# A change to a kernel

A Trainium2 kernel in Tile. Each change is traced through the code before it is run; then its result is given, and at the end why.

## The inputs

From the reference program:

~~~python
D_MODEL = 1024
BATCH = 1
SEQ = 512
DEPTH = 2
GRID_W = 64
CTX_LEN = 256
CONV_W = 1024
CONV_K = 3
N_HEADS = 8
N_KV_HEADS = 2
HEAD_DIM = 128
GROUP = N_HEADS // N_KV_HEADS
Q_BLOCK = 128
ROPE_THETA = 10000.0
ROPE_AXIS_DIM = HEAD_DIM // 2
ROPE_PAIRS = ROPE_AXIS_DIM // 2
ATTN_SCALE = HEAD_DIM ** -0.5
GLA_HEADS = 4
GLA_DK = D_MODEL // 2
GLA_DV = D_MODEL
GLA_DKH = GLA_DK // GLA_HEADS
GLA_DVH = GLA_DV // GLA_HEADS
GLA_RANK = 16
GLA_TAU = 16.0
GLA_CHUNK = 64
N_BRANCH = 3
EPS = 1e-6
IN_SPLITS = (CONV_W, CONV_W, CONV_W, CONV_W,
             N_HEADS * HEAD_DIM, N_KV_HEADS * HEAD_DIM, N_KV_HEADS * HEAD_DIM,
             N_HEADS * HEAD_DIM,
             GLA_DK, GLA_DK, GLA_DV, GLA_RANK, GLA_RANK, GLA_DV,
             N_BRANCH * D_MODEL)
IN_WIDTH = sum(IN_SPLITS)
kernel_name = "hybrid_conv_gqa_gla_prefix_dit"
_drawn_inputs = setup_inputs
def setup_inputs(seed: int = 0) -> dict:
    key = jax.random.key(seed)
    ks = jax.random.split(key, 24)
    n = jax.random.normal
    f32 = jnp.float32
    return {
        "x": n(ks[0], (BATCH, SEQ, D_MODEL), f32),
        "c": n(ks[1], (BATCH, D_MODEL), f32),
        "ctx": n(ks[2], (BATCH, CTX_LEN, D_MODEL), f32),
        "c_ctx": n(ks[3], (D_MODEL,), f32),
        "w_ada": n(ks[4], (DEPTH, D_MODEL, 3 * D_MODEL), f32) * D_MODEL ** -0.5,
        "b_ada": 0.02 * n(ks[5], (DEPTH, 3 * D_MODEL), f32),
        "g_pre": 1.0 + 0.02 * n(ks[6], (DEPTH, D_MODEL), f32),
        "g_post": 1.0 + 0.02 * n(ks[7], (DEPTH, D_MODEL), f32),
        "w_in": n(ks[8], (DEPTH, D_MODEL, IN_WIDTH), f32) * D_MODEL ** -0.5,
        "conv_w": n(ks[9], (DEPTH, CONV_K, CONV_W), f32) * CONV_K ** -0.5,
        "q_norm_g": 1.0 + 0.02 * n(ks[10], (DEPTH, HEAD_DIM), f32),
        "k_norm_g": 1.0 + 0.02 * n(ks[11], (DEPTH, HEAD_DIM), f32),
        "w_decay_fwd": n(ks[12], (DEPTH, GLA_RANK, GLA_DK), f32) * GLA_RANK ** -0.5,
        "b_decay_fwd": 0.01 * n(ks[13], (DEPTH, GLA_DK), f32),
        "w_decay_bwd": n(ks[14], (DEPTH, GLA_RANK, GLA_DK), f32) * GLA_RANK ** -0.5,
        "b_decay_bwd": 0.01 * n(ks[15], (DEPTH, GLA_DK), f32),
        "gla_norm_g": 1.0 + 0.02 * n(ks[16], (DEPTH, GLA_DVH), f32),
        "w_br_conv": n(ks[17], (DEPTH, CONV_W, D_MODEL), f32) * CONV_W ** -0.5,
        "w_br_attn": n(ks[18], (DEPTH, N_HEADS * HEAD_DIM, D_MODEL), f32) * (N_HEADS * HEAD_DIM) ** -0.5,
        "w_br_gla": n(ks[19], (DEPTH, GLA_DV, D_MODEL), f32) * GLA_DV ** -0.5,
        "b_gate": 0.02 * n(ks[20], (DEPTH, N_BRANCH * D_MODEL), f32),
        "w_out": n(ks[21], (DEPTH, D_MODEL, D_MODEL), f32) * D_MODEL ** -0.5,
    }
def setup_inputs(seed=0):
    import zlib
    import numpy as np
    out = dict(_drawn_inputs(seed))
    spreads = {}
    factors = {'g_post': 3.634,
     'q_norm_g': 8.0,
     'k_norm_g': 8.0,
     'b_decay_fwd': 8.0,
     'b_decay_bwd': 8.0,
     'gla_norm_g': 8.0,
     'b_gate': 8.0}
    for name, (base, spread) in spreads.items():
        noise = np.random.default_rng([zlib.crc32(name.encode()), seed]).standard_normal(out[name].shape)
        drawn = base * np.exp(spread * noise) if base else spread * noise
        out[name] = __import__('jax').numpy.asarray(drawn.astype(out[name].dtype))
    for name, factor in factors.items():
        out[name] = (out[name] * factor).astype(out[name].dtype)
    return out
~~~

## The kernel

This version passes the check below. Parts that the changes do not touch are left out, as marked.

~~~python
from contextlib import ExitStack
import numpy as np
import concourse.bass as bass
import concourse.tile as tile
from concourse import mybir
from concourse._compat import with_exitstack
F32 = mybir.dt.float32
F32R = mybir.dt.float32r
BF16 = mybir.dt.bfloat16
U8 = mybir.dt.uint8
AF = mybir.ActivationFunctionType
ALU = mybir.AluOpType
AX = mybir.AxisListType
P = 128
D = 1024
NK = D // P
NLAT, NCTX = 512, 256
NT = NLAT + NCTX
DEPTH = 2
HD = 128
# ... lines 21 to 24 left out
O_Q, O_K, O_V, O_ZA = 4096, 5120, 5376, 5632
O_GQ, O_GK, O_GV, O_RF, O_ZG, O_MG = 6656, 7168, 7680, 8704, 8736, 9760
V_PRE, V_ADA, V_GATE, V_CONV, V_DF, V_DB, V_GN, V_N = 0, 8, 24, 48, 72, 76, 80, 82
PARTS = ((0, 0), (0, 1), (1, 0))
# ... lines 29 to 35 stand in the diff
    "q_ctx": (2400, 1500), "q": (1500, 1500), "q_rope": (2500, 2500), "q_rot": (2500, 2500), "q_tr0": (5000, 5000),
    "q_tr1": (1500, 1950), "values": (1000, 1000), "weights": (1500, 1500), "scores": (2000, 2500),
    "g_r": (1920, 2400), "g_q": (1500, 1500), "g_parts": (0, 0), "g_decays": (1000, 1000), "g_k": (1500, 1500),
# ... lines 39 to 43 left out
class Unit:
    def __init__(self, load, prep=None, ring="raw", out="hl", ns=1460.0):
        self.load, self.prep, self.ring, self.out, self.ns = load, prep, ring, out, ns
# ... lines 47 to 53 stand in the diff
def weave(main, side):
    total, want = sum(s.cost for s in main), sum(s.lat for s in side)
    scale = total / max(want, 1e-9)
    out, i, done, need = [], 0, 0.0, 0.0
    for s in side:
        need += s.lat * scale
        while i < len(main) and done + 1e-6 < need:
            done += main[i].cost
            out.append(main[i])
            i += 1
        out.append(s)
    return out + main[i:]
@with_exitstack
def trunk(ctx, tc, T, out):
# ... lines 68 to 70 left out
    dram = ctx.enter_context(tc.tile_pool(name="dram", bufs=1, space=bass.MemoryType.DRAM))
    ctx.enter_context(tc.manual_schedule())
    def H(dt=F32, name="h"):
        return pool.tile([P, NT], dt, tag="H", bufs=16, name=name)
    def G(dt=F32, name="g"):
        return pool.tile([P, NT], dt, tag="G", bufs=13, name=name)
    def M(dt=F32, name="m"):
        return pool.tile([P, NT], dt, tag="M", bufs=2, name=name)
    def L(dt=F32, name="l"):
        return pool.tile([P, 512], dt, tag="L", bufs=3, name=name)
    def small(shape, name, bufs=2, dt=F32):
# ... lines 82 to 86 left out
    mm, act, dve, pl = nc.tensor.matmul, nc.scalar, nc.vector, nc.gpsimd
    load = nc.sync.dma_start
    def tt(o, a, b, op, e=dve):
        e.tensor_tensor(out=o, in0=a, in1=b, op=op)
# ... lines 91 to 96 stand in the diff
    mhalf = pool.tile([P, 1], F32, name="mhalf")
    cst = pool.tile([P, NK, 32], F32, name="cst")
    mod = pool.tile([P, 512], F32, name="mod")
    def new_raw():
        return pool.tile([P, 1024], F32, tag="raw", bufs=RAW_BUFS, name="raw")
    def tr(o, i, n=P):
        nc.tensor.transpose(o, i, ident[:n, :n])
    def rstd_of(ms, n):
        r = small([P, 12], "rstd", bufs=3)[:, :n]
        tt(r, ms, mhalf.to_broadcast([P, n]), ALU.pow, pl)
# ... lines 107 to 116 left out
    def unit(w, cols, k0, nk, split=True):
        n = nk * sum(c[1] for c in cols)
        def start(u):
            u.raw = new_raw()
            rv = u.raw[:, :n].rearrange("p (k c) -> p k c", k=nk)
            at = 0
            for c0, cw in cols:
                load(out=rv[:, :, at:at + cw], in_=w[k0 * P:(k0 + nk) * P, c0:c0 + cw].rearrange("(k p) c -> p k c", p=P))
                at += cw
# ... lines 126 to 133 stand in the diff
        return [unit(w, cols, 0, 4), unit(w, cols, 4, 4)]
    def new_h():
        return pool.tile([P, 2 * NT], F32R, tag="hT", bufs=NK, name="hT")
# ... lines 137 to 148 left out
        if kb in hTa:
# ... lines 150 to 155 left out
    def gemm_a(ps, w, src, kbs=range(NK)):
        for kb in kbs:
# ... lines 158 to 161 left out
        for kb in range(NK):
# ... lines 163 to 166 left out
    def col_steps(u, src, ntok, evac, before=None, side=False):
        st = {}
        c = (24 * (216 + (109 if ntok > NLAT else 0))) / 4
        halves = ((0, NLAT), (NLAT, NT)) if side else ((0, HN), (HN, NT))
        segs = [slice(*x) for x in halves] if ntok > NLAT else [slice(0, ntok)]
        def piece(i):
# ... lines 173 to 180 left out
            gemm_a(st["ps"], u.val, src, range(2 * i, 2 * i + 2))
# ... lines 182 to 185 left out
    def pair_units(wa, ca, wb, cb):
        raws, val = [], {}
        def start(u, w, c0):
            u.raw = new_raw()
            load(out=u.raw.rearrange("p (k c) -> p k c", k=NK), in_=w[:, c0:c0 + P].rearrange("(k p) c -> p k c", p=P))
# ... lines 191 to 202 stand in the diff
            tt(blocks(b, 0), blocks(b, 0), blocks(b, 1), ALU.add, pl)
            tt(blocks(a, 0), blocks(b, 0), blocks(a, 0), ALU.subtract, pl)
            tt(blocks(a, 1), blocks(a, 1), blocks(a, 0), ALU.subtract, pl)
# ... lines 206 to 221 stand in the diff
        u1 = Unit(lambda u: None, prep_s1, ring="none", out="s1", ns=0.0)
        ud = Unit(lambda u: None, prep_d, ring="none", ns=0.0)
        up.until, us.until = u1, ud
        ua.follows, ua.wait = us, 6000.0
        ud.follows, ud.wait = u1, 4000.0
        return up, us, ua, u1, ud, val
    def pair_steps(wa, ca, wb, cb, evac):
        up, us, ua, u1, ud, val = pair_units(wa, ca, wb, cb)
        st = {}
        qs, rest = range(NQ), range(2 * NQ, NK)
        half = lambda kb, t: [hTa[kb][:, s, t * HN:(t + 1) * HN] for s in range(2)]
        even, odd = [2 * q for q in qs], [2 * q + 1 for q in qs]
        lo, up_ = slice(0, HN), slice(HN, NT)
        def product(name, ks, xs, more=None):
            ps = psB()[:, :HN]
            todo = [(val[name](k), x) for k, x in zip(ks, xs)]
            if more is not None:
                todo += [(val[more[0]](k), half(k, more[1])) for k in rest]
# ... lines 240 to 271 left out
    def small_vectors(l, vec, start=None):
# ... lines 273 to 288 left out
            v = pool.tile([P, V_N], F32, tag="vec", bufs=2, name="vec")
# ... lines 290 to 298 left out
    def ada_unit(l, cols, kb):
        def go(u):
            raw = new_raw()
# ... lines 302 to 305 left out
    def ada_rows(l, cols, r0s):
        us = [ada_unit(l, cols, kb) for kb in range(NK)]
# ... lines 308 to 321 left out
    def to_columns(vec, k0, nk, r0s, c0, rows):
        pt = psB()
# ... lines 324 to 342 left out
        us, st = [], {}
        for k0, nk in ((0, 3), (3, 3), (6, 2)):
# ... lines 345 to 377 left out
        act.copy(out=gb[t, j], in_=pb)
# ... lines 379 to 405 left out
        act.copy(out=ht[:, 0, :], in_=hf)
# ... lines 407 to 411 left out
    def attention(l, nq, u_dram, z_d=None, z_done=()):
        w = T["w_in"][l]
        S = []
# ... lines 415 to 471 left out
        def burst_out(st, n, heads, extra=None):
            ps, tbs = st["ps"][n]
# ... lines 474 to 481 left out
        for g in range(2):
            kv, K = {}, {}
            us = units_b(w, [(O_K + g * HD, HD), (O_V + g * HD, HD)])
            def take_v(ps, tbs, K=K):
# ... lines 486 to 488 left out
                src = ps[:, :n * 256].rearrange("p (b c) -> p b c", c=256)[:, :, P:]
                hi, lo = (t[:, tbs[0] * P:(tbs[0] + n) * P].rearrange("p (b c) -> p b c", c=P) for t in K["v"])
# ... lines 491 to 502 left out
            for hp in range(2):
                h0 = g * 4 + hp * 2
# ... lines 505 to 522 left out
                def scores(n, Q=Q, K=K):
                    j, tp = n["j"], n["tp"]
                    n["pe"] = []
                    for tb in (2 * tp, 2 * tp + 1):
                        ps = psA()
                        qs = slice(tb * P, (tb + 1) * P)
                        k0 = 0 if tp < 2 else NLAT
# ... lines 530 to 532 left out
                        mx, nmx, sm, rs = (small([P, 1], s, bufs=4) for s in ("mx", "nmx", "sm", "rs"))
# ... lines 534 to 538 left out
                def weights(n, h0=h0):
                    tp = n["tp"]
                    blocks = range(6) if tp < 2 else range(4, 6)
                    k0 = blocks[0] * P
                    n["pT"] = []
                    n["U"] = L(name="uo")
                    if z_d is not None:
                        h = h0 + n["j"]
                        assert h in z_done
                        load(out=n["U"][:, 256:], in_=z_d[h * P:(h + 1) * P, tp * 256:(tp + 1) * 256])
                    for i0 in range(0, len(blocks), 3):
                        pt = psA()
                        nb = min(3, len(blocks) - i0)
                        for qi in range(2):
                            for i in range(nb):
                                kc = slice(blocks[i0 + i] * P, (blocks[i0 + i] + 1) * P)
                                tr(pt[:, i * 256 + qi * P:i * 256 + (qi + 1) * P], n["pe"][qi][0][:, kc])
                        hl = (G(F32R, name="pThi"), G(F32R, name="pTlo"))
                        sub_parts(hl[0][:, :nb * 256], hl[1][:, :nb * 256], pt[:, :nb * 256])
                        n["pT"].append(hl)
                def normal(n):
# ... lines 560 to 566 stand in the diff
                    po = psB()
                    for i, kb in enumerate(blocks):
                        for z, (a, b) in enumerate(PARTS):
                            mm(po[:, :256], lhsT=K["v"][a][:, kb * P:(kb + 1) * P],
                               rhs=n["pT"][i // 3][b][:, (i % 3) * 256:(i % 3 + 1) * 256],
                               start=(i == 0 and z == 0), stop=(i == len(blocks) - 1 and z == 2))
                    U = n["U"][:, :256]
                    if z_d is not None:
                        tt(U, po[:, :256], n["U"][:, 256:], ALU.mult)
                    else:
                        act.copy(out=U, in_=po[:, :256])
                    h = h0 + n["j"]
                    later.append(lambda: load(out=u_dram[h * P:(h + 1) * P, tp * 256:(tp + 1) * 256], in_=U))
                ns = [{"j": j, "tp": tp} for j in range(2) for tp in range(nq // 256)]
                for i in range(len(ns) + 2):
                    if i >= 2:
                        S.append(Step(lambda n=ns[i - 2], f=values: f(n), cost=2000, lat=slack("values")))
                    if 1 <= i <= len(ns):
                        S.append(Step(lambda n=ns[i - 1], f=weights: f(n), cost=1300, lat=slack("weights")))
                    if i < len(ns):
                        def sn(n=ns[i], f=scores, g_=normal):
                            f(n)
                            g_(n)
# ... lines 590 to 596 stand in the diff
        S = []
        R = {}
        def load_r(u):
            u.raw = new_raw()
            pl.memset(u.raw, 0.0)
            rv = u.raw.rearrange("p (k c) -> p k c", k=NK)
            for i in range(3):
                load(out=rv[:, :, 32 * i:32 * i + 32], in_=w[:, O_RF:O_RF + 32].rearrange("(k p) c -> p k c", p=P))
        ur = Unit(load_r, lambda u: split_unit(u, 1024, NK))
        def evac_r(ps, st):
            R["r"] = G(F32R, name="rT")
# ... lines 608 to 615 left out
        Hds = [{} for _ in range(4)]
        S.append(Step(lambda: decay_weights(0, Hds[0])))
        S += side_cols(ur, NT, evac_r, slack("g_r"))
        heads = []
        def decay_weights(h, Hd):
            raw = L(name="wdr")[:96, :256].rearrange("p (d c) -> p d c", d=2)
            pl.memset(raw, 0.0)
            for d, name in enumerate(("w_decay_fwd", "w_decay_bwd")):
                for i in range(3):
                    r0 = 32 * i + 16 * d
                    load(out=raw[r0:r0 + 16, d, :], in_=T[name][l][:, h * P:(h + 1) * P])
            Hd["wraw"] = raw
        def decay_parts(Hd):
            wd = G(F32R, name="wd")[:96, :256].rearrange("p (d c) -> p d c", d=2)
            raw = Hd["wraw"]
# ... lines 631 to 657 left out
        for h in range(4):
# ... lines 659 to 665 left out
            def v_burst(us, tbs, big, Hd=Hd):
# ... lines 667 to 671 left out
                at = 0
# ... lines 673 to 763 left out
                            dve.scalar_tensor_tensor(out=new, in0=Hd["S"][d][c], scalar=Hd["tot"][:, d, c:c + 1],
                                                     in1=ps[:, o:o + 256], op0=ALU.mult, op1=ALU.add)
                        Hd["S"][d][order[d][i + 1]] = new
            def outs(cp, Hd=Hd, v_of=v_of):
                ps = psA()
                ss = small([P, 2], "sso", bufs=3)
                for i in range(2):
                    c = 2 * cp + i
# ... lines 772 to 776 left out
                    for z, (a, b) in enumerate(terms):
                        mm(ps[:, i * 256:(i + 1) * 256], lhsT=a[:, cs], rhs=b, start=(z == 0), stop=(z == len(terms) - 1))
# ... lines 779 to 809 stand in the diff
            S += side_cols(unit_a(w, O_GK + h * HD), NT, evac_k, slack("g_k"))
            S.append(Step(lambda Hd=Hd: decays2(Hd), lat=slack("g_decays2")))
            uv = units_b(w, [(O_GV + h * DVH, DVH)])
            S.append(Step(diagonal, cost=1000, lat=slack("g_diag")))
            for lev in range(7):
                S.append(Step(lambda lev=lev, f=level: f(lev), cost=1000, lat=slack("g_lev0" if lev == 0 else "g_lev")))
# ... lines 816 to 819 left out
            if h == 3:
                S[-1].last_h = True
            S.append(Step(finals, lat=slack("g_fin")))
            S.append(Step(key_tr, cost=1300, lat=slack("g_ktr")))
            S.append(Step(q_finals, lat=slack("g_qfin")))
            if h < 3:
                S.append(Step(lambda h=h: decay_weights(h + 1, Hds[h + 1]), lat=0))
            S.append(Step(lambda f=states: f(0, 2), cost=1730, lat=slack("g_st0")))
            S.append(Step(lambda f=states: f(2, 4), cost=1730, lat=slack("g_st1")))
            S.append(Step(lambda f=states: f(4, 5), cost=870, lat=slack("g_st2")))
            ncp = nqb // 2
            for i in range(ncp + 2):
                if i >= 2:
                    S.append(Step(lambda cp=i - 2, f=out_tr: f(cp), cost=450, lat=slack("g_outtr")))
                if 1 <= i <= ncp:
                    S.append(Step(lambda cp=i - 1, f=scaled: f(cp), lat=slack("g_scaled")))
                if i < ncp:
                    S.append(Step(lambda cp=i, f=outs: f(cp), cost=2600, lat=slack("g_outs")))
            heads.append(S)
            S = []
        return heads
    def conv_y(l, nq, vec, sink, kbs=range(NK)):
        w = T["w_in"][l]
        segs = [(0, NLAT)] + ([(NLAT, NT)] if nq > NLAT else [])
        S = []
        for kb in kbs:
# ... lines 846 to 848 left out
            def evac_c(ps, st, c=c):
                c["u"] = H(name="u")
# ... lines 851 to 857 left out
            def taps(i, c=c, tap=tap):
# ... lines 859 to 861 left out
                    pl.tensor_scalar(out=c["cv"][:, :nq], in0=u[:, :nq], scalar1=tap(1), scalar2=None, op0=ALU.mult)
                cv = c["cv"]
# ... lines 864 to 866 left out
            def evac_z(ps, st, c=c):
                sz = c["u"] = M(name="sz")
# ... lines 869 to 871 left out
            def evac_b(ps, st, c=c, kb=kb):
                cv = c["cv"]
                for x, p in ps:
                    tt(cv[:, x], cv[:, x], p, ALU.mult)
                y = c["u"]
                tt(y[:, :nq], cv[:, :nq], y[:, :nq], ALU.mult)
                sink(kb, y)
            for o, f in ((O_CC, evac_c), (O_CX, evac_x), (O_CZ, evac_z), (O_CB, evac_b)):
                steps = col_steps(unit_a(w, o + kb * P), src_h, nq, f, side=nq > NLAT and o in (O_CC, O_CX))
                if o == O_CZ and kb > 0:
                    for i, s_ in enumerate(steps):
                        s_.fn = (lambda g=s_.fn, i=i, t_=taps: (g(), t_(i)))
                elif o == O_CZ:
# ... lines 885 to 891 stand in the diff
        def conv_pairs(kb):
            c = {}
# ... lines 894 to 900 stand in the diff
                if i == 0:
                    c["cv"] = H(name="cv")
                    pl.tensor_scalar(out=c["cv"], in0=u, scalar1=tap(1), scalar2=None, op0=ALU.mult)
                cv = c["cv"]
                for a, b in ((0, NLAT), (NLAT, NT))[i - 2:i - 1] if i >= 2 else ():
                    for o, x, w_ in ((cv[:, a + 1:b], u[:, a:b - 1], tap(0)), (cv[:, a:b - 1], u[:, a + 1:b], tap(2))):
                        dve.scalar_tensor_tensor(out=o, in0=x, scalar=w_, in1=o, op0=ALU.mult, op1=ALU.add)
            def evac_zb(z, d):
# ... lines 909 to 916 stand in the diff
                zb[i].fn = (lambda g=zb[i].fn, i=i: (g(), taps(i)))
            return pair_steps(w, O_CC + kb * P, w, O_CX + kb * P, evac_cx) + zb
        def act_pairs(off, dst, func, bias_at=None, done=None):
            S = []
            for kb in range(0, NK, 2):
                def evac(c, d, kb=kb):
                    e = H(name="e2")
                    bias = (lambda k: {}) if bias_at is None else (
                        lambda k: {"bias": vec["v"][:, bias_at + k:bias_at + k + 1]})
                    act.activation(out=e, in_=d, func=func, **bias(kb + 1))
                    act.activation(out=c, in_=c, func=func, **bias(kb))
                    exp_table()
                    store(dst[rows(kb), :], c)
                    store(dst[rows(kb + 1), :], e)
                    if done is not None:
                        done.extend((kb, kb + 1))
                S += pair_steps(w, off + kb * P, w, off + (kb + 1) * P, evac)
# ... lines 934 to 940 stand in the diff
            load(out=u.raw, in_=src[kb * P:(kb + 1) * P, :])
        return [Unit(lambda u, kb=kb: start(u, kb), lambda u: Y.append(split_to(u.raw, NT)), out="now", ns=1100.0) for kb in range(NK)]
    def behind(before, us, products, cost):
        g = [Step(lambda: None, [u], cost) for u in us]
        p = products
        S = before[:-4] + [g[0], before[-4], g[1], before[-3], g[2], before[-2], g[3], before[-1]]
        S += [p[0], p[4], g[4], g[5], p[1], p[5], g[6], g[7], p[2], p[6], p[3], p[7]]
        return S + p[8:]
    def split_to(src, n, where=None):
        where = where or H
        hi, lo = where(F32R, name="hi"), where(F32R, name="lo")
        sub_parts(hi[:, :n], lo[:, :n], src)
        return hi, lo
    def gated_y(l, nq, off, u_dram, Y):
        S = []
        for kb in range(NK):
# ... lines 957 to 959 left out
            def evac(ps, st):
                sz = M(name="sz")
# ... lines 962 to 966 left out
    def branch(l, nq, br, wname, Y, vec, mg_dram, sg_d=None):
        def src_y(kb, c):
            return [t[:, c] for t in Y[kb]]
        S = []
        for nb in range(NK):
# ... lines 972 to 980 left out
            def before(st, c=c, rows=rows, tile_of=tile_of):
# ... lines 982 to 984 left out
                if br > 0:
                    st["m"] = tile_of(name="m")
                    load(out=st["m"][:, :nq], in_=mg_dram[br - 1][rows, :nq])
            def evac_y(ps, st, c=c, rows=rows):
                sg = c["sg"]
                for x, p in ps:
                    tt(sg[:, x], sg[:, x], p, ALU.mult)
                if br > 0:
                    tt(sg[:, :nq], sg[:, :nq], st["m"][:, :nq], ALU.add)
                later.append(lambda: load(out=mg_dram[br][rows, :nq], in_=sg[:, :nq]))
            if sg_d is None:
                S += col_steps(unit_a(T["w_in"][l], O_MG + br * D + nb * P), src_h, nq, evac_g)
            S += col_steps(unit_a(T[wname][l], nb * P), src_y, nq, evac_y, before)
# ... lines 998 to 1004 stand in the diff
                sz[kb] = H(name="sz")
                act.activation(out=sz[kb][:, :nq], in_=ps[0][1], func=AF.Silu)
            early += col_steps(unit_a(w, O_ZG + kb * P), src_h, nq, evac_z)
        for nb in range(NK):
            def evac_g(ps, st, nb=nb):
                sg[nb] = H(name="sg")
# ... lines 1011 to 1032 stand in the diff
                pl.dma_start(out=st["m"][:, :nq], in_=mg_dram[1][nb * P:(nb + 1) * P, :nq])
                if sg_d is not None:
                    sg[nb] = G(name="sg")
                    load(out=sg[nb], in_=sg_d[nb * P:(nb + 1) * P, :])
            def evac_y(ps, st, nb=nb):
                t = sg[nb]
                for x, p in ps:
                    tt(t[:, x], t[:, x], p, ALU.mult)
# ... lines 1041 to 1048 stand in the diff
        S = []
        o0, gb, fl = {}, {}, {}
        ps0 = {}
        u0 = [unit(w, [(0, 512)], 2 * i, 2) for i in range(4)]
        u1 = [unit(w, [(512, 512)], 2 * i, 2) for i in range(4)]
        def prep_wo(u):
            rv = u.raw.rearrange("p (k c) -> p k c", k=2)
            u.val = []
            for k in range(2):
                b = h_base[2 * u1.index(u) + k] = new_h()
# ... lines 1059 to 1063 left out
        def first(i):
# ... lines 1065 to 1126 left out
        at = {(3, 1): (0, 4), (4, 0): (4, 8), (4, 1): (8, 12), (5, 0): (12, 16)}
# ... lines 1128 to 1142 left out
    prog = []
# ... lines 1144 to 1153 left out
        load(out=ident, in_=T["ident"])
# ... lines 1155 to 1161 left out
        a = pool.tile([P, V_N], F32, tag="vec", bufs=2, name="avec")[:, :24]
# ... lines 1163 to 1178 left out
    def set_masks(l0, l1):
        n = (l1 - l0) * P
        raw = M(name="mraw")[:, :n]
        pl.dma_start(out=raw, in_=T["masks"][:, l0:l1, :].rearrange("p l t -> p (l t)"))
        pl.tensor_copy(out=masks[:, l0:l1, :].rearrange("p l t -> p (l t)"), in_=raw)
    def h_steps(t, kbs, vec, on_dve=False):
        tbs = (4, 5) if t else (0, 1, 2, 3)
        st, S = {"dve": 1} if on_dve else {}, []
        for kb in kbs:
            S.append(Step(lambda kb=kb: make_h(kb, [xn[tb] for tb in tbs], t, vec, st)))
            S.append(Step(lambda kb=kb: make_h_low(kb, t, st)))
        return S
    x0T = {}
# ... lines 1192 to 1198 stand in the diff
        if kb % 2:
            act.copy(out=f, in_=ps[:, :NT])
        else:
            dve.tensor_copy(out=f, in_=ps[:, :NT])
    def first_h(q, vec):
        f, T_ = x0T, {}
        def scaled():
            for kb in (2 * q, 2 * q + 1):
                for t, c in ((0, slice(0, NLAT)), (1, slice(NLAT, NT))):
                    sc, sh = vec["sc"][:, t, kb:kb + 1], vec["sh"][:, t, kb:kb + 1]
                    dve.tensor_scalar(out=f[kb][:, c], in0=f[kb][:, c], scalar1=sc, scalar2=sh, op0=ALU.mult, op1=ALU.add)
                act.copy(out=hTa[kb][:, 0, :], in_=f[kb])
        def sums():
# ... lines 1212 to 1218 left out
            lo, up = slice(0, HN), slice(HN, NT)
# ... lines 1220 to 1223 left out
        def low():
            for kb in (2 * q, 2 * q + 1):
                tt(hTa[kb][:, 1, :], f[kb], hTa[kb][:, 0, :].bitcast(F32), ALU.subtract)
        def parts():
            for i in (2, 1, 3, 4):
                if q < NQ:
                    v = H(F32R, name="tx").rearrange("p (s n) -> p s n", s=2)
                    sub_parts(v[:, 0, :], v[:, 1, :], T_[i])
                    TX[i][q] = [v[:, 0, :], v[:, 1, :]]
        return [Step(scaled), Step(sums), Step(low), Step(parts)]
    def zipped(*lists):
        return [s for group in zip(*lists) for s in group]
# ... lines 1236 to 1239 left out
    sv = small_vectors(0, v0, pl.dma_start)
    prog += [Step(setup, cost=3500.0)]
    tbs = (0, 1, 2, 3, 4, 5)
    prog += [Step(lambda tb=tb: load_x0(tb), cost=1460.0) for tb in tbs[:4]]
    quarters = [ada_quarter(q, v0) for q in range(4)]
    prog[-1].opens = list(quarters[0][0][0].units)
    def norm_steps(tbs):
        S = []
        for i in range(len(tbs) + 1):
            if i < len(tbs):
                S.append(Step(lambda tb=tbs[i]: norm_x0(tb)))
            if i > 0:
                S.append(Step(lambda tb=tbs[i - 1]: scale_x0(tb)))
        return S
# ... lines 1254 to 1260 stand in the diff
        vec = vecs[l]
        u_att = dram.tile([D, NT], F32, name=f"u_att{l}")
        u_gla = dram.tile([D, NT], F32, name=f"u_gla{l}")
        mg_dram = [dram.tile([D, NT], F32, name=f"mg{l}_{b}") for b in range(2)]
        merged = []
        Ya, Yb = [], []
        keep = lambda kb, y, Ya=Ya, nq=nq: Ya.append(split_to(y[:, :nq], nq))
        y_d = [dram.tile([D, NT], F32, name=f"sp{i}") for i in range(6)] if l == 0 else None
        if l == 0:
            keep = lambda kb, y, dst=y_d[0]: later.append(lambda: load(out=dst[:P, :], in_=y))
        conv = conv_y(l, nq, vec, keep, range(1) if l == 0 else range(NK))
        z_done = []
        att = attention(l, nq, u_att, y_d[4] if l == 0 else None, z_done)
        C, X, Z = conv[:4], conv[4:8], conv[8:12]
        if l == 0:
# ... lines 1276 to 1282 stand in the diff
        else:
            hs = lagged(h_steps(0, range(NK), vec))
# ... lines 1285 to 1326 stand in the diff
            prog += w_out(l, (0, 1, 2, 3), merged, xn, [])
    units, last_use, hold = [], {}, {}
    for i, s in enumerate(prog):
        if s.opens:
            for u in s.opens:
                hold[id(u)] = i + 1
        for u in s.units:
# ... lines 1334 to 1380 stand in the diff
        for f in pending:
            f()
# ... lines 1383 to 1397 left out
        same = (i[:, None] // (2 * m)) == (i[None, :] // (2 * m))
# ... lines 1399 to 1421 left out
~~~

## The check

Each version is built for the chip and then run in the instruction-level simulator with its race detector on. The run must end, and the outputs must be finite and agree with the reference within bounds. A version can fail by a data race, a semaphore race, a deadlock, NaN or inf, wrong values, a read of memory that it has not written, or a refusal by the build. The simulator fills memory that was never written with NaN and refuses most reads of bytes that still belong to an earlier tile. Tile gives a tile its slot at its first write; tiles of one tag take their slots in the order in which the code first writes them, while other ready work may be reordered; a deadlock over slots is found when the kernel is built. The race detector takes semaphore waits and drains, with what follows from them, as order. Queue order serves between TensorE's matmuls and transposes, except in the row-tile case below; on another engine it does not order a compute instruction's write after an earlier compute instruction's read, whatever the distance. It also counts as data races, when nothing orders them, two engines on one PSUM bank and 32-partition quadrant, reads included; two matmuls from different row tiles of one tiling mode into one bank and quadrant; and two Pool instructions in which different Q7 cores both read or both write the same 16 partitions, the cores being counted from each operand's start partition. A wait on an engine's compute instruction covers its earlier compute instructions. Most reads of SBUF or PSUM bytes last written under another tensor's name are refused, padding included.

## Change 1, to the kernel above

~~~diff
--- before.py
+++ after.py
@@ -29,7 +29,8 @@
 RAW_BUFS, HL_BUFS = 4, 4
 LOAD_NS = 3500.0
 SETTLE_NS = 2500.0
-AHEAD = {"raw": RAW_BUFS, "G": 4, "hl": HL_BUFS, "wo": 4, "s1": 1, "now": 99, "none": 99}
+REST_NS = 1000.0
+AHEAD = {"raw": RAW_BUFS, "G": 5, "hl": HL_BUFS, "wo": 4, "s1": 1, "now": 99, "none": 99}
 HN, NQ = NT // 2, 3
 SLACK = {
     "kv_ctx": (2400, 1500), "kv": (1500, 1200), "k_rope": (1000, 2000), "k_rot": (2500, 2500), "k_tr": (4000, 4000),
@@ -47,7 +48,7 @@
         self.raw = self.val = None
         self.until = self
         self.follows, self.wait = None, 0.0
-        self.done = -1e9
+        self.done, self.prepped, self.split, self.rest = -1e9, False, False, None
 class Step:
     def __init__(self, fn, units=(), cost=1.0, lat=0.0, opens=()):
         self.fn, self.units, self.cost, self.lat, self.opens = fn, list(units), cost, lat, opens
@@ -91,6 +92,9 @@
     def sub_parts(hi, lo, src):
         act.copy(out=hi, in_=src)
         tt(lo, src, hi.bitcast(F32), ALU.subtract)
+    def halves(hi, lo, src):
+        act.copy(out=hi, in_=src)
+        return lambda: tt(lo, src, hi.bitcast(F32), ALU.subtract)
     ident = pool.tile([P, P], F32, name="ident")
     masks = pool.tile([P, 7, P], U8, name="masks")
     one = pool.tile([P, 1], F32, name="one")
@@ -126,8 +130,8 @@
         return Unit(start, (lambda u: split_unit(u, n, nk)) if split else None)
     def split_unit(u, n, nk):
         hl = pool.tile([P, 2, 1024], F32R, tag="hl", bufs=HL_BUFS, name="hl")
-        sub_parts(hl[:, 0, :n], hl[:, 1, :n], u.raw[:, :n])
         u.val = [hl[:, s, :n].rearrange("p (k c) -> p k c", k=nk) for s in range(2)]
+        return halves(hl[:, 0, :n], hl[:, 1, :n], u.raw[:, :n])
     def unit_a(w, c0):
         return unit(w, [(c0, P)], 0, NK)
     def units_b(w, cols):
@@ -191,12 +195,12 @@
             raws.append(u.raw)
         def blocks(raw, k):
             return raw[:, :NQ * 256].rearrange("p (q two c) -> p q two c", q=NQ, two=2)[:, :, k, :]
-        def split(n, raw):
+        def split(name, n, raw):
             hl = pool.tile([P, 2, 1024], F32R, tag="hl", bufs=HL_BUFS, name="hl")
-            sub_parts(hl[:, 0, :n], hl[:, 1, :n], raw[:, :n])
-            return lambda kb: [hl[:, s, kb * P:(kb + 1) * P] for s in range(2)]
+            val[name] = lambda kb: [hl[:, s, kb * P:(kb + 1) * P] for s in range(2)]
+            return halves(hl[:, 0, :n], hl[:, 1, :n], raw[:, :n])
         def prep_p(u):
-            val["p"] = split(1024, raws[0])
+            return split("p", 1024, raws[0])
         def prep_sums(u):
             a, b = raws
             r = slice(NQ * 256, 1024)
@@ -206,16 +210,19 @@
             if NQ < 4:
                 tt(a[:, r], a[:, r], b[:, r], ALU.subtract, pl)
         def prep_a(u):
-            val["a"] = split(1024, raws[0])
+            return split("a", 1024, raws[0])
         def prep_s1(u):
             a, b = raws
             s1 = pool.tile([P, 2, NQ * P], F32R, tag="s1", bufs=1, name="s1")
             v = lambda i: s1[:, i, :].rearrange("p (q c) -> p q c", q=NQ)
-            sub_parts(v(0), v(1), blocks(b, 0))
-            tt(blocks(b, 0), blocks(b, 1), blocks(a, 0), ALU.subtract, pl)
             val["s1"] = lambda q: [s1[:, s, q * P:(q + 1) * P] for s in range(2)]
+            low = halves(v(0), v(1), blocks(b, 0))
+            def rest():
+                low()
+                tt(blocks(b, 0), blocks(b, 1), blocks(a, 0), ALU.subtract, pl)
+            return rest
         def prep_d(u):
-            val["d"] = split(1024, raws[1])
+            return split("d", 1024, raws[1])
         up = Unit(lambda u: start(u, wa, ca), prep_p)
         us = Unit(lambda u: start(u, wb, cb), prep_sums, out="none")
         ua = Unit(lambda u: None, prep_a, ring="none", ns=0.0)
@@ -560,7 +567,7 @@
                     k0 = 0 if n["tp"] < 2 else NLAT
                     for pe, sm, rs in n["pe"]:
                         dve.reciprocal(out=rs, in_=sm)
-                        dve.tensor_scalar(out=pe[:, k0:], in0=pe[:, k0:], scalar1=rs, scalar2=None, op0=ALU.mult)
+                        act.activation(out=pe[:, k0:], in_=pe[:, k0:], func=AF.Copy, scale=rs)
                 def values(n, K=K, h0=h0):
                     tp = n["tp"]
                     blocks = range(6) if tp < 2 else range(4, 6)
@@ -590,7 +597,7 @@
                         S.append(Step(sn, cost=1950, lat=slack("scores")))
         return S
     later = []
-    def gla(l, nq, u_dram, vec, sz):
+    def gla(l, nq, u_dram, vec, sz, z_d=None, z_done=()):
         w = T["w_in"][l]
         slack = lambda name: SLACK[name][l]
         nqb = nq // P
@@ -779,31 +786,45 @@
                 for i in range(2):
                     square_sum(ps[:, i * 256:(i + 1) * 256], ss[:, i:i + 1])
                 Hd["o", cp] = (ps, rstd_of(mean_eps(ss, 2, DVH), 2))
-            def scaled(cp, Hd=Hd):
+            def scaled(cp, Hd=Hd, h=h):
                 ps, r = Hd["o", cp]
                 o = L(name="on")
                 for i in range(2):
                     dve.tensor_scalar(out=o[:, i * 256:(i + 1) * 256], in0=ps[:, i * 256:(i + 1) * 256],
                                       scalar1=r[:, i:i + 1], scalar2=None, op0=ALU.mult)
                 Hd["on", cp] = o
+                if z_d is not None:
+                    assert 2 * h + 1 in z_done
+                    Hd["z", cp] = L(name="zg")
+                    load(out=Hd["z", cp].rearrange("p (j t) -> p j t", j=2),
+                         in_=z_d[2 * h * P:(2 * h + 2) * P, cp * 256:(cp + 1) * 256].rearrange("(j p) t -> p j t", p=P))
             def out_tr(cp, Hd=Hd, h=h):
                 pt, o = psB(), Hd["on", cp]
                 for j in range(2):
                     for i in range(2):
                         tr(pt[:, (2 * j + i) * P:(2 * j + i + 1) * P], o[:, i * 256 + j * P:i * 256 + (j + 1) * P])
-                if h == 3:
+                if z_d is not None:
+                    if h == 3 and cp == 0:
+                        for j in range(2):
+                            sz[6 + j] = G(name="y")
+                    for j in range(2):
+                        y = sz[6 + j][:, cp * 256:(cp + 1) * 256] if h == 3 else o[:, j * 256:(j + 1) * 256]
+                        dve.scalar_tensor_tensor(out=y, in0=pt[:, j * 256:(j + 1) * 256], scalar=vec["v"][:, V_GN + j:V_GN + j + 1],
+                                                 in1=Hd["z", cp][:, j * 256:(j + 1) * 256], op0=ALU.mult, op1=ALU.mult)
+                elif h == 3:
                     for j in range(2):
                         z = sz[6 + j][:, cp * 256:(cp + 1) * 256]
                         dve.scalar_tensor_tensor(out=z, in0=pt[:, j * 256:(j + 1) * 256], scalar=vec["v"][:, V_GN + j:V_GN + j + 1],
                                                  in1=z, op0=ALU.mult, op1=ALU.mult)
+                else:
+                    for j in range(2):
+                        act.activation(out=o[:, j * 256:(j + 1) * 256], in_=pt[:, j * 256:(j + 1) * 256], func=AF.Copy,
+                                       scale=vec["v"][:, V_GN + j:V_GN + j + 1])
+                if h == 3:
                     return
-                U = o
-                for j in range(2):
-                    act.activation(out=U[:, j * 256:(j + 1) * 256], in_=pt[:, j * 256:(j + 1) * 256], func=AF.Copy,
-                                   scale=vec["v"][:, V_GN + j:V_GN + j + 1])
                 later.append(lambda: load(
                     out=u_dram[2 * h * P:(2 * h + 2) * P, cp * 256:(cp + 1) * 256].rearrange("(j p) t -> p j t", p=P),
-                    in_=U.rearrange("p (j t) -> p j t", j=2)))
+                    in_=o.rearrange("p (j t) -> p j t", j=2)))
             S.append(Step(lambda Hd=Hd: decay_parts(Hd), lat=slack("g_parts")))
             S += side_cols(unit_a(w, O_GQ + h * HD), nq, evac_q, slack("g_q"))
             S.append(Step(lambda h=h, Hd=Hd: decays(h, Hd), cost=700, lat=slack("g_decays")))
@@ -885,7 +906,7 @@
                     steps[3].fn = (lambda g=steps[3].fn, t_=taps: (g(), [t_(i) for i in range(4)]))
                 S += steps
         return S
-    def first_projections(vec, y_d, sg_d, z_d, z_done):
+    def first_projections(vec, y_d, sg_d, z_d, z_done, zg_done):
         w = T["w_in"][0]
         store = lambda dst, src: later.append(lambda: load(out=dst, in_=src))
         rows = lambda kb: slice(kb * P, (kb + 1) * P)
@@ -894,7 +915,7 @@
             def tap(t):
                 return vec["v"][:, V_CONV + t * 8 + kb:V_CONV + t * 8 + kb + 1]
             def evac_cx(u, d):
-                tt(u, d, u, ALU.mult)
+                tt(u, d, u, ALU.mult, pl)
                 c["u"] = u
             def taps(i):
                 u = c["u"]
@@ -909,8 +930,8 @@
                 cv = c["cv"]
                 act.activation(out=z, in_=z, func=AF.Silu)
                 exp_table()
-                tt(cv, d, cv, ALU.mult)
-                tt(cv, cv, z, ALU.mult)
+                tt(cv, d, cv, ALU.mult, pl)
+                tt(cv, cv, z, ALU.mult, pl)
                 store(y_d[rows(kb), :], cv)
             zb = pair_steps(w, O_CZ + kb * P, w, O_CB + kb * P, evac_zb)
             for i in range(4):
@@ -934,7 +955,7 @@
             return S
         conv = sum((conv_pairs(kb) for kb in range(1, NK)), [])
         gates = [act_pairs(O_MG + b * D, sg_d[b], AF.Sigmoid, V_GATE + 8 * b) for b in range(3)]
-        return conv, gates, [act_pairs(O_ZA, z_d[0], AF.Silu, done=z_done), act_pairs(O_ZG, z_d[1], AF.Silu)]
+        return conv, gates, [act_pairs(O_ZA, z_d[0], AF.Silu, done=z_done), act_pairs(O_ZG, z_d[1], AF.Silu, done=zg_done)]
     def load_y(src, Y):
         def start(u, kb):
             u.raw = new_raw()[:, :NT]
@@ -998,7 +1019,7 @@
         return S
     def branch_c(l, nq, u_dram, vec, mg_dram, merged, sz, sg_d=None, z_d=None):
         w = T["w_in"][l]
-        sg, Y = {}, {}
+        sg, Y, u = {}, {}, {}
         early, gating, rest = [], [], []
         for kb in range(NK):
             def evac_z(ps, st, kb=kb):
@@ -1011,22 +1032,20 @@
                 act.activation(out=sg[nb][:, :nq], in_=ps[0][1], func=AF.Sigmoid,
                                bias=vec["v"][:, V_GATE + 16 + nb:V_GATE + 17 + nb])
             early += col_steps(unit_a(w, O_MG + 2 * D + nb * P), src_h, nq, evac_g)
+        def fetch(kb):
+            u[kb] = (M if z_d is None else G)(name="u")
+            load(out=u[kb][:, :nq], in_=u_dram[kb * P:(kb + 1) * P, :nq])
+            if z_d is not None:
+                sz[kb] = u[kb]
         def gate(kb):
-            u = (M if z_d is None else G)(name="u")
-            load(out=u[:, :nq], in_=u_dram[kb * P:(kb + 1) * P, :nq])
-            if z_d is not None:
-                load_sz(kb)
-            tt(sz[kb][:, :nq], sz[kb][:, :nq], u[:, :nq], ALU.mult)
-        def load_sz(kb):
-            sz[kb] = G(name="sz")
-            load(out=sz[kb], in_=z_d[kb * P:(kb + 1) * P, :])
+            tt(sz[kb][:, :nq], sz[kb][:, :nq], u[kb][:, :nq], ALU.mult)
         def parts(kb):
             v = new_h().rearrange("p (s n) -> p s n", s=2)
             Y[kb] = v[:, 0, :], v[:, 1, :]
             sub_parts(v[:, 0, :nq], v[:, 1, :nq], sz[kb][:, :nq])
         def src_y(kb, c):
             return [t[:, c] for t in Y[kb]]
-        gating = [[Step(lambda kb=kb: gate(kb)), Step(lambda kb=kb: parts(kb))] for kb in range(NK)]
+        gating = [[Step(lambda f=f, kb=kb: f(kb)) for f in (fetch, gate, parts)] for kb in range(NK)]
         for nb in range(NK):
             def before(st, nb=nb):
                 st["m"] = (M if z_d is None else G)(name="m")
@@ -1041,8 +1060,6 @@
                 tt(st["m"][:, :nq], t[:, :nq], st["m"][:, :nq], ALU.add)
                 merged.append(split_to(st["m"][:, :nq], nq))
             rest += col_steps(unit_a(T["w_br_gla"][l], nb * P), src_y, nq, evac_y, before)
-        if z_d is not None:
-            early = [Step(lambda kb=kb: load_sz(kb)) for kb in (6, 7)]
         return early, gating, rest
     def w_out(l, order, merged, xn, h_ctx):
         w = T["w_out"][l]
@@ -1192,7 +1209,7 @@
     def raw_h(kb):
         h_base[kb] = new_h()
         h_views(kb, 0)
-        f = x0T[kb] = (M if kb < 2 else G)(name="x0T")
+        f = x0T[kb] = (M if kb < 2 else H if kb < 6 else G)(name="x0T")
         ps = psA()
         for tb in range(6):
             tr(ps[:, tb * P:(tb + 1) * P], xn[tb][kb // 4][:, (kb % 4) * P:(kb % 4 + 1) * P])
@@ -1254,7 +1271,7 @@
     ctx_loads = [Step(lambda tb=tb: load_x0(tb), cost=1460.0) for tb in tbs[4:]]
     prog += ctx_loads
     quarters[0][0][0].cost = 5000.0
-    prog += norm_steps(tbs) + [Step(lambda kb=kb: raw_h(kb)) for kb in range(NK)] + sv[:1]
+    prog += norm_steps(tbs) + [Step(lambda kb=kb: raw_h(kb)) for kb in range(4)] + sv[:1]
     h0 = [first_h(q, v0) for q in range(4)]
     for l in range(DEPTH):
         nq = NT if l == 0 else NLAT
@@ -1276,7 +1293,7 @@
             (q0, f0), (q1, f1), (q2, f2), (q3, f3) = quarters
             split = lambda u: Step(lambda: None, u[0].units)
             ctx_loads[-1].opens = C[0].units
-            prog += q0 + [f0] + h0[0][:1] + [split(C)] + h0[0][1:]
+            prog += q0 + [Step(lambda kb=kb: raw_h(kb)) for kb in range(4, NK)] + [f0] + h0[0][:1] + [split(C)] + h0[0][1:]
             prog += [C[0], split(X)] + q1 + [X[0], split(Z), f1] + h0[1] + [Z[0], C[1]] + q2 + [X[1], f2] + h0[2] + [Z[1], C[2]]
             prog += q3 + [X[2], f3] + h0[3] + [sv[1], Z[2], C[3], X[3], Z[3]]
             prog += [Step(lambda: set_masks(0, 4)), Step(lambda: set_masks(4, 7))]
@@ -1285,42 +1302,44 @@
             prog += [att.pop(0)] + hs[:6] + [C[0]] + hs[6:8] + [X[0]] + hs[8:10] + [C[1]] + hs[10:12] + [X[1]] + hs[12:14] + [C[2]] + hs[14:] + [X[2], C[3], X[3]] + Z
         conv = conv[12:]
         sz = {}
-        heads = gla(l, nq, u_gla, vec, sz)
+        zg_done = []
+        heads = gla(l, nq, u_gla, vec, sz, *((y_d[5], zg_done) if l == 0 else ()))
         mods_next = []
         if l < DEPTH - 1:
             nv = vecs[l + 1]
             mods_next += small_vectors(l + 1, nv) + ada_half(l + 1, 0, nv) + ada_half(l + 1, 1, nv)
         mods_next += gate_rows(l)
         if l == 0:
-            pairs, gates, paths = first_projections(vec, y_d[0], y_d[1:4], y_d[4:], z_done)
+            pairs, gates, paths = first_projections(vec, y_d[0], y_d[1:4], y_d[4:], z_done, zg_done)
             early, gating, rest = branch_c(l, nq, u_gla, vec, mg_dram, merged, sz, y_d[3], y_d[5])
-            first = behind(gates[0] + gates[1] + paths[1] + gates[2], load_y(y_d[0], Ya),
+            first = behind(gates[0] + gates[1] + gates[2], load_y(y_d[0], Ya),
                            branch(l, nq, 0, "w_br_conv", Ya, vec, mg_dram, y_d[1]), 1500.0)
             last = branch(l, nq, 1, "w_br_attn", Yb, vec, mg_dram, y_d[2])
-            main = behind(weave(conv + paths[0] + pairs + first, mods_next), load_y(u_att, Yb), last, 2500.0)
+            main = behind(weave(conv + paths[0] + paths[1] + pairs + first, mods_next), load_y(u_att, Yb), last, 2500.0)
             for s in main:
                 s.cost = max(s.cost, 1.0)
             side = att + sum(heads, [])
-            side.insert(len(side) - 12, early[0])
-            side.insert(len(side) - 12, early[1])
             woven = weave(main, side)
-            at = 2 + next(i for i, s in enumerate(woven) if getattr(s, "last_h", False))
-            for kb in range(6):
-                for g in gating[kb]:
-                    woven.insert(at, g)
-                    at += 3
-            prog += woven + [gating[6][1], rest[0], rest[4], gating[7][1]] + zipped(rest[1:4], rest[5:8]) + rest[8:]
+            at = 1 + next(i for i, s in enumerate(woven) if getattr(s, "last_h", False))
+            tail = woven[at:]
+            extra = [x for i in range(8) for x in (([gating[i][0]] if i < 6 else []) + ([gating[i - 2][2]] if i >= 2 else []))]
+            woven = woven[:at]
+            for i, x in enumerate(extra):
+                woven += tail[:2] + [x]
+                tail = tail[2:]
+            prog += woven + tail + [gating[6][2], rest[0], rest[4], gating[7][2]] + zipped(rest[1:4], rest[5:8]) + rest[8:]
         else:
             early, gating, rest = branch_c(l, nq, u_gla, vec, mg_dram, merged, sz)
             prog += weave(conv + branch(l, nq, 0, "w_br_conv", Ya, vec, mg_dram), att + heads[0])
             main = weave(gated_y(l, nq, O_ZA, u_att, Yb) + branch(l, nq, 1, "w_br_attn", Yb, vec, mg_dram) + early[:32], mods_next)
             late = early[32:]
             for kb in range(6):
-                late.insert(4 + 5 * kb, gating[kb][0])
-            late.insert(len(late) - 2, gating[0][1])
+                late.insert(2 + 5 * kb, gating[kb][0])
+                late.insert(5 + 5 * kb, gating[kb][1])
+            late.insert(len(late) - 2, gating[0][2])
             prog += weave(main + late, sum(heads[1:], []))
-            prog += [gating[kb][1] for kb in range(1, 4)] + [rest[0], rest[4]] + [gating[4][1], gating[5][1]]
-            prog += [rest[1], rest[5], gating[6][1], gating[7][1], rest[2], rest[6], rest[3], rest[7]] + rest[8:]
+            prog += [gating[kb][2] for kb in range(1, 4)] + [rest[0], rest[4]] + [gating[4][2], gating[5][2]]
+            prog += [rest[1], rest[5], gating[6][2], gating[7][2], rest[2], rest[6], rest[3], rest[7]] + rest[8:]
         if l < DEPTH - 1:
             prog += w_out(l, (4, 5, 0, 1, 2, 3), merged, xn, h_steps(1, range(NK), nv))
         else:
@@ -1334,47 +1353,65 @@
             if id(u) not in last_use:
                 units.append(u)
             last_use[id(u)] = i
+    line = [u for u in units if u.prep and u.out != "now"]
     n_load = n_prep = 0
-    index = {id(u): n for n, u in enumerate(units)}
     def live(i, ring):
         n = 0
-        for k, u in enumerate(units[:n_load]):
+        for u in units[:n_load]:
             if u.ring == ring:
-                n += (index[id(u.until)] >= n_prep) if u.prep else (last_use[id(u)] >= i)
-            if u.prep and u.out == ring and k < n_prep:
+                n += (not u.until.split) if u.prep else (last_use[id(u)] >= i)
+            if u.prepped and u.out == ring:
                 n += last_use[id(u)] >= i
         return n
     clock, settled, ends = 0.0, 0, []
-    dma, arrival = 0.0, {}
-    def advance(i, need):
+    dma = 0.0
+    def finish(u):
+        if u.rest:
+            u.rest()
+        u.rest, u.split, u.done = None, True, clock
+    def prepare(u):
+        u.rest, u.prepped, u.done = u.prep(u), True, clock
+        if not u.rest:
+            finish(u)
+    def advance(i, needed):
         nonlocal n_load, n_prep, settled, dma
+        for u in units[:n_load]:
+            if u.rest and clock >= u.done + REST_NS:
+                finish(u)
+        must = max([line.index(u) for u in needed if u in line], default=-1)
         moved = True
         while settled < i and ends[settled] + SETTLE_NS <= clock:
             settled += 1
         while moved:
             moved = False
-            if n_load < len(units) and live(i, units[n_load].ring) < AHEAD[units[n_load].ring] and first_ok(units[n_load], i):
-                units[n_load].load(units[n_load])
-                dma = max(dma, clock) + units[n_load].ns
-                arrival[n_load] = dma + LOAD_NS
+            if n_load < len(units) and live(i, units[n_load].ring) < AHEAD[units[n_load].ring] and i >= hold.get(id(units[n_load]), 0):
+                u = units[n_load]
+                u.load(u)
+                dma = max(dma, clock) + u.ns
+                u.arrival = dma + LOAD_NS
                 n_load += 1
                 moved = True
-            if n_prep < n_load:
-                u = units[n_prep]
-                due = n_prep <= need or (u.out != "now" and clock >= arrival[n_prep] and (not u.follows or clock >= u.follows.done + u.wait))
-                if not u.prep or (due and live(i if n_prep <= need else settled, u.out) < AHEAD[u.out]):
-                    if u.prep:
-                        u.prep(u)
-                    u.done = clock
+            if n_prep < len(line) and line[n_prep] in units[:n_load]:
+                u = line[n_prep]
+                due = n_prep <= must or (clock >= u.arrival and (not u.follows or (u.follows.split and clock >= u.follows.done + u.wait)))
+                if due and live(i if n_prep <= must else settled, u.out) < AHEAD[u.out]:
+                    if u.follows and not u.follows.split:
+                        finish(u.follows)
+                    prepare(u)
                     n_prep += 1
                     moved = True
-    def first_ok(u, i):
-        return i >= hold.get(id(u), 0)
+                    if n_prep <= must:
+                        finish(u)
+        for u in needed:
+            if u.prep and not u.prepped and u.out == "now":
+                prepare(u)
+            if u.rest:
+                finish(u)
     for i, s in enumerate(prog):
         if i > 0:
-            advance(i, max([index[id(u)] for u in s.units], default=-1))
+            advance(i, s.units)
         pending, later[:] = list(later), []
-        assert all(index[id(u)] < n_prep for u in s.units), i
+        assert all(u in units[:n_load] and (u.split or not u.prep) for u in s.units), i
         s.fn()
         clock += s.cost
         ends.append(clock)
~~~

### Trace

1. Inventory in diff order.
- Constants: `REST_NS = 1000.0`; `AHEAD["G"]` 4 to 5. `Unit` gains `prepped, split, rest`.
- `halves`: emits the `hi` copy, returns a closure for the `lo` subtract. `split_unit`, `split`, `prep_p`, `prep_a`, `prep_s1`, `prep_d` return it.
- `normal`: softmax scaling moves from VectorE to ScalarE.
- `gla`: takes `z_d`, `z_done`; `scaled` adds an `L` tile `zg`; `out_tr` multiplies by z; `sz[6..7]` become `G` tiles written there.
- `first_projections`: three multiplies go to `pl`; `zg_done` is added.
- `branch_c`: `fetch`, `gate`, `parts`; the `load_sz` loads go.
- `raw_h`: kb 2..5 use tag `H`; kb 4..7 move after `q0`.
- Layer order: `paths[1]` goes earlier; gating is re-inserted.
- `advance`: a `line` of preparable units, deferred `rest`, `finish`, `prepare`.

2. `normal`: `act.activation(out=pe[:, k0:], in_=pe[:, k0:], func=AF.Copy, scale=rs)`. Does ScalarE take a per-partition scale? The Trainium skill's ScalarE page gives scale as an immediate or a `[128,1]` pointer operand, and `rs` is `[P, 1]`, written just before by `dve.reciprocal`. Tile orders that read. Legal.

3. z in `gla`. `zg` is loaded as (p, j, t) from rows `2*h*P:(2*h+2)*P`, 256 columns, filling 512. `pt` holds j at `j*256`, tokens i inside it. `in1=Hd["z", cp][:, j*256:(j+1)*256]` matches. The only PSUM input is `pt`, so VectorE may run it. For h = 3, cp 0, 1, 2 cover columns 0..767 of `y`, all that `parts` reads at nq = 768. For h < 3, u_gla now carries the product already, and layer 0 no longer calls `gate`. One multiply each way; consistent.

4. Is z written before it is read? `done.extend` runs at the evacuation while the store sits in `later` for one step. `paths[1]` comes right after `paths[0]` in `main`, ahead of 14 conv pairs and 12 gate pairs, while `side` begins with all of attention. Head 0's `scaled` is therefore far behind, and `assert 2 * h + 1 in z_done` catches gross misorder. Closed by the position in `main`.

5. `L` has 3 slots. During head h < 3, `wdr` of h+1 holds one until `decay_parts`, and `on0`, `zg0` hold two. `out_tr(0)` ends `zg0`, so `on1` takes that slot. `zg1` needs `on0`, whose store is issued after the next step's `fn`. If no main step falls between `out_tr(0)` and `scaled(1)`, the store is written after the `zg1` load. Ready work may be reordered past a blocked first write, and the `g_scaled` slack is in a line left out. This remains a possible deadlock, not shown.

6. `pl` multiplies: `tt(u, d, u, ALU.mult, pl)`. GpSimd cannot touch PSUM. `u` and `cv` live in SBUF (`cv` is stored by DMA). Where `d` lives is decided in left-out lines 240 to 271; no verdict rests on it.

7. `G` tiles: before, `gate` took `u` and `sz` per kb; now there is one tile per kb, plus two `y`. Fewer `G` tiles are taken in all. `extra` gives f0, f1, f2, p0, f3, p1, f4, p2, f5, p3, p4, p5, so each `parts` follows its `fetch`. kb 6 and 7 come after the tail, when the last `out_tr` has written them. `raw_h` still runs kb 4..7 before `h0[2]` and `h0[3]`. Nothing is unwritten here.

8. Deferred halves. For the pair units, which later unit overwrites a raw that a closure still reads?
- `prep_p` now emits `act.copy(hi, raws[0])` and defers `lo = raws[0] - hi`.
- `prep_sums` writes that same buffer in place: `tt(blocks(a, 0), blocks(b, 0), blocks(a, 0), ALU.subtract, pl)`, then `blocks(a, 1)`, then `a[:, r]`. Here `a` is `raws[0]`.
- `prep_s1` defers its low and puts its own overwrite of `blocks(b, 0)` inside the same `rest`, after `low()`: correct.
- `prep_a` reads a; `prep_s1` does not write a: harmless. `prep_d` reads b, after `ud.follows = u1`: closed by `finish(u.follows)`.
So the only dangerous pair is `up` then `us`.

9. Does anything force `up.rest` before `us` is prepared? The links are `ua.follows, ua.wait = us, 6000.0` and `ud.follows, ud.wait = u1, 4000.0`; `us.follows` stays None. In `advance`, `if u.follows and not u.follows.split: finish(u.follows)` therefore does nothing for `us`. `prepare(u)` finishes only units whose prep returned no closure. Rests older than 1000 ns are finished once, at the top of `advance`, before the `while moved` loop. `if n_prep <= must: finish(u)` covers only units needed by the present step.

10. Timing by hand. `us` is loaded after `up`, so `us.arrival` is at least 1460 ns later. If `up` were always prepared the moment it arrived, steps of over 1000 ns might let `rest` run first. But `up` also waits its turn in `line` and for `hl`.
- First pair: `up` and `us` may be prepared in different calls.
- Middle pair k+1: raw allows 4, that is two pairs, so both its raws load while pair k is being prepared. Pair k then spends 6000 ns between `us` and `ua`, and 4000 ns more between `u1` and `ud`. By then both arrivals of pair k+1 have long passed.
- Once `ud(k)` is prepared, hl holds p, a and d of k, 3 < 4, so `up(k+1)` is due: `prepare(up)` sets `rest` at this clock. The loop turns again with `moved = True`; the next in line, `us(k+1)`, has `out="none"` (limit 99), arrival passed and no `follows`, so it is prepared at the same clock.
The issued order is: hi copy of a, sums overwriting a, and later `lo = a' - hi`.
There are over 30 pairs in layer 0.

11. Effect. Tile tracks dependencies in program order, so the subtract properly waits for the Pool writes and reads a'. There is no race and every byte is written. hi + lo then represents `a'`, for example b0 + b1 - a0, in place of a0. The product on `val["p"]` mixes the two weights, an error the size of the weights, finite, feeding gates, z and conv.

12. Weighing. The step 8 to 10 fault follows from printed lines and the scheduler's own numbers, whatever order the chip keeps. The `L` question of step 5 and the operand of step 6 would be met at build but depend on unseen lines. The forecast is that the kernel builds, runs to the end and gives finite outputs that disagree with the reference.

Verdict before the run: it gives wrong values (chance of passing: 14 in 100).

### Result

The version deadlocked.

~~~text
DeadlockException: Deadlock detected!
Tile zg_7871 (needed by I-7872, InstDMACopy from kernel.py::799) is waiting for a slot of tag 'L' of pool 'pool' (bufs=3); all of that tag's slots are held by on_7790, on_7868, wdr_7566.
If the tiles on a line above must be live at the same time, raise bufs= for their tag or give some of them another tag.
  line 1455, in kernel: with tile.TileContext(nc) as tc:
~~~

## Trying a fix

Step 5 found this: `zg_7871` needs one of the 3 `L` slots held by `wdr_7566`, `on_7790` and `on_7868`; the store freeing `on_7790` follows its load on the sync queue. `wdr` can come later. Steps 8 to 10 also hold: `us` overwrites what `up` defers.

~~~diff
--- before.py
+++ after.py
@@ -230,4 +230,5 @@
         ud = Unit(lambda u: None, prep_d, ring="none", ns=0.0)
         up.until, us.until = u1, ud
+        us.follows = up
         ua.follows, ua.wait = us, 6000.0
         ud.follows, ud.wait = u1, 4000.0
@@ -844,6 +845,4 @@
             S.append(Step(key_tr, cost=1300, lat=slack("g_ktr")))
             S.append(Step(q_finals, lat=slack("g_qfin")))
-            if h < 3:
-                S.append(Step(lambda h=h: decay_weights(h + 1, Hds[h + 1]), lat=0))
             S.append(Step(lambda f=states: f(0, 2), cost=1730, lat=slack("g_st0")))
             S.append(Step(lambda f=states: f(2, 4), cost=1730, lat=slack("g_st1")))
@@ -851,4 +850,6 @@
             ncp = nqb // 2
             for i in range(ncp + 2):
+                if i == ncp + 1 and h < 3:
+                    S.append(Step(lambda h=h: decay_weights(h + 1, Hds[h + 1]), lat=0))
                 if i >= 2:
                     S.append(Step(lambda cp=i - 2, f=out_tr: f(cp), cost=450, lat=slack("g_outtr")))
~~~

Without `wdr`, `on1` takes the third `L` slot and `zg1` that of `zg0`; `on2` and `zg2` take those of `on0` and `zg1`. `wdr` then takes the slot of `on1`, whose store is already written. `us.follows = up` puts the deferred subtract before the sums. No space is added. The remaining risks are `G` or `H` counts later in the program and the memory of `d` in the Pool multiplies, which rest on left-out lines. Chance of passing: 68 in 100.

The patched version passed the check.

The run confirms that the slot deadlock is gone; it was not run on a chip. The patch cures it and gives up the earlier fetch of `wdr`. No run tested `us.follows = up` alone. "Steps 8 to 10 also hold" is too wide: step 9's "covers only units needed by the present step" is false. That `scaled` directly follows `out_tr` rests on left-out slack.

## Why change 1 failed

The rule is in the check: tiles of one tag that must live together beyond `bufs` cannot all get slots, and such a deadlock is found when the kernel is built. Here the load blocked on a slot also holds back the store behind it on `nc.sync`. Before the change, two `on` tiles plus `wdr` fitted. In the patched loop two `on` and one `zg` fit, and `wdr` comes after the last `scaled`.

On a chip. The build stops while the instructions are being ordered, so no program exists and nothing reaches a chip.

The trace in hindsight. Step 5 had the cause and let it go. It saw that "`zg1` needs `on0`, whose store is issued after the next step's `fn`", and then assumed that "Ready work may be reordered past a blocked first write" could rescue the store.

Two printed lines speak against that: `load = nc.sync.dma_start` puts the load and the store on one queue, and `ctx.enter_context(tc.manual_schedule())` stands in `trunk`. The `later` / `pending` order, met twice per head for three heads, deserved more weight.

Step 12 put a wrong-value fault first although a slot deadlock ends the build before any value exists, and it said that the kernel builds.

The `prep_p` / `prep_sums` fault was never run by itself. The patched version lacks it, because `us.follows` is now `up`: `us` is either held until `up` is split, or `finish(u.follows)` comes first.

Step 8 called `ua` harmless without testing `up.until = u1`. Once `u1` is split, `live` counts the raw slot as free, a count that is right only if the closure of `ua` has run by then. The patched version adds no link for that; its passing run shows no failure from it. Whether any step makes `u1` split first depends on which units the steps of `pair_steps` need, and those lines are left out.

Step 9 misread `if n_prep <= must: finish(u)`. There `n_prep` has already been raised, so the line finishes each unit prepared ahead of the last needed one in `line`, needed or not, and leaves the last one to the loop over `needed`.

To carry over. When a change adds a tile to a tag with few slots, count every live tile of that tag at the new first write, including one prefetched for the next iteration and one whose freeing store is deferred behind the next step on the same DMA queue.
